# A change to a kernel

A Trainium2 kernel in Tile. Each change is traced through the code before it is run; then its result is given, and at the end why.

## The inputs

From the reference program:

~~~python
D_MODEL = 1024
BATCH = 1
SEQ = 512
DEPTH = 2
N_EVEN = (DEPTH + 1) // 2
N_ODD = DEPTH // 2
HEAD_DIM = 64
D_CONV_A = D_MODEL // 2
N_FOX_HEADS = (D_MODEL // 2) // HEAD_DIM
D_FOX = N_FOX_HEADS * HEAD_DIM
SHORT_CONV_WIDTH = 3
CONFORMER_CONV_WIDTH = 31
BLOCK_Q = 128
_FF_RAW = -(-8 * D_MODEL // 3)
D_FF = -(-_FF_RAW // 256) * 256
RMS_EPS = 1e-6
LN_EPS = 1e-5
OFF_GB = 0
OFF_GC = OFF_GB + D_CONV_A
OFF_XA = OFF_GC + D_CONV_A
OFF_Q = OFF_XA + D_CONV_A
OFF_K = OFF_Q + D_FOX
OFF_V = OFF_K + D_FOX
OFF_F = OFF_V + D_FOX
D_IN_EVEN = OFF_F + N_FOX_HEADS
kernel_name = "hybrid_shortconv_fox_conformer_swiglu"
_drawn_inputs = setup_inputs
def setup_inputs(seed: int = 0) -> dict:
    key = jax.random.key(seed)
    ks = jax.random.split(key, 20)
    f32 = jnp.float32
    nrm = lambda k, shape, s: (jax.random.normal(k, shape, f32) * s)
    gain = lambda k, shape: 1.0 + 0.05 * jax.random.normal(k, shape, f32)
    return {
        "x": jax.random.normal(ks[0], (BATCH, SEQ, D_MODEL), f32),
        "norm_mix_pre": gain(ks[1], (DEPTH, D_MODEL)),
        "norm_mix_post": gain(ks[2], (DEPTH, D_MODEL)),
        "norm_ffn_pre": gain(ks[3], (DEPTH, D_MODEL)),
        "norm_ffn_post": gain(ks[4], (DEPTH, D_MODEL)),
        "w_in": nrm(ks[5], (N_EVEN, D_MODEL, D_IN_EVEN), D_MODEL ** -0.5),
        "b_forget": 1.0 + 3.0 * jax.random.uniform(ks[6], (N_EVEN, N_FOX_HEADS), f32),
        "w_short_conv": nrm(ks[7], (N_EVEN, SHORT_CONV_WIDTH, D_CONV_A), SHORT_CONV_WIDTH ** -0.5),
        "w_out": nrm(ks[8], (N_EVEN, D_CONV_A + D_FOX, D_MODEL), (D_CONV_A + D_FOX) ** -0.5),
        "w_pw1": nrm(ks[9], (N_ODD, D_MODEL, 2 * D_MODEL), D_MODEL ** -0.5),
        "b_pw1": nrm(ks[10], (N_ODD, 2 * D_MODEL), 0.02),
        "w_dw": nrm(ks[11], (N_ODD, CONFORMER_CONV_WIDTH, D_MODEL), CONFORMER_CONV_WIDTH ** -0.5),
        "b_dw": nrm(ks[12], (N_ODD, D_MODEL), 0.02),
        "ln_g": gain(ks[13], (N_ODD, D_MODEL)),
        "ln_b": nrm(ks[14], (N_ODD, D_MODEL), 0.02),
        "w_pw2": nrm(ks[15], (N_ODD, D_MODEL, D_MODEL), D_MODEL ** -0.5),
        "b_pw2": nrm(ks[16], (N_ODD, D_MODEL), 0.02),
        "w_ffn_in": nrm(ks[17], (DEPTH, D_MODEL, 2 * D_FF), D_MODEL ** -0.5),
        "w_ffn_out": nrm(ks[18], (DEPTH, D_FF, D_MODEL), D_FF ** -0.5),
    }
def setup_inputs(seed=0):
    import zlib
    import numpy as np
    out = dict(_drawn_inputs(seed))
    spreads = {}
    factors = {'b_pw1': 4.777, 'ln_b': 5.17, 'b_pw2': 3.138}
    for name, (base, spread) in spreads.items():
        noise = np.random.default_rng([zlib.crc32(name.encode()), seed]).standard_normal(out[name].shape)
        drawn = base * np.exp(spread * noise) if base else spread * noise
        out[name] = __import__('jax').numpy.asarray(drawn.astype(out[name].dtype))
    for name, factor in factors.items():
        out[name] = (out[name] * factor).astype(out[name].dtype)
    return out
~~~

## The kernel

This version passes the check below. Parts that the changes do not touch are left out, as marked.

~~~python
import numpy as np
import concourse.bass as bass
import concourse.tile as tile
from concourse import mybir
from concourse.masks import make_identity
F32 = mybir.dt.float32
FR = mybir.dt.float32r
I32 = mybir.dt.int32
AF = mybir.ActivationFunctionType
ALU = mybir.AluOpType
AX = mybir.AxisListType
P = 128
T = 512
D = 1024
NK = D // P
NF = 22
ROUNDS = ((0, 5), (5, 10), (10, 16), (16, 22))
CLASSIC = 4
TB = T // P
HT = T // 2
NH = 8
HD = 64
TAPS = 31
STAT0 = 5
STAT1 = 15
GATES = 45
LAG = 3
LEAD = 8
FILL = 3.35
FILL_LAST = 1.1
MIXF0 = 0
MIXF1 = 3
MIXF2 = 0
POST0 = (4, 4, 5, 5)
POST1 = (11, 13, 19, 18)
AP0 = (5, 3, 4)
AP1 = (10, 10, 10)
BP0 = (4, 5, 5)
BP1 = (12, 11, 11)
LATE0 = (3, 6, 4)
LATE1 = (13, 12, 10)
AFTER = (3, 5, 5, 6, 6, 6, 7)
FIRST = 1
MEANP = 6
# ... lines 45 to 50 left out
WIDE = 2
WARM = 10
SHIFTS = (3, 6, 5, 5, 6, 5, 6)
BUILD = ('PPPPPDPP', 'PPAPDDPA', 'APPPADDD', 'PPPPPPPD', 'PPAPDDDD', 'PDPDDDPP', 'PPPPPPPD')
Q = P // 4
LAST_TAPS = 20
POOL_POST = (0, 1, 3, 5)
POOL_MEAN = (1, 2, 3, 4, 5)
# ... lines 59 to 62 left out
PAD = TAPS - 1
RMS_EPS = 1e-6
LN_EPS = 1e-5
NEG = -3.0e38
BANKS = {"g": 4, "s": 2, "p": 1, "o": 1}
V_MIX_PRE = 0
V_MIX_POST = V_MIX_PRE + 16
V_FFN_PRE = V_MIX_POST + 16
V_FFN_POST = V_FFN_PRE + 16
V_SC = V_FFN_POST + 16
V_PW1 = V_SC + 12
V_DW = V_PW1 + 16
V_BDW = V_DW + 8 * TAPS
V_LNG = V_BDW + 8
V_LNB = V_LNG + 8
V_PW2 = V_LNB + 8
V_BF = V_PW2 + 8
NV = V_BF + 1
def trunk(tc, x, vec, bands, w_xa, w_in, w_v, w_f, w_out, w_fi, w_fo, w_p1, w_p2, out):
    nc = tc.nc
    act = nc.scalar.activation
    tt = nc.vector.tensor_tensor
# ... lines 85 to 87 left out
    with tc.tile_pool(name="sb", bufs=1) as sb, tc.tile_pool(
        name="ps", bufs=1, space=bass.MemoryType.PSUM
    ) as pp, tc.tile_pool(name="dr", bufs=1, space=bass.MemoryType.DRAM) as dr:
        uid = [0]
        def alloc(tag, shape=(P, T), dt=F32, bufs=1):
            uid[0] += 1
            return sb.tile(list(shape), dt, name=f"{tag}_{uid[0]}", tag=tag, bufs=bufs)
        def psum(tag="g", shape=(P, T)):
            uid[0] += 1
            return pp.tile(list(shape), F32, name=f"p{tag}_{uid[0]}", tag=f"p{tag}", bufs=BANKS[tag])
        def slot(i, shape=(P, T), dt=FR):
            return alloc(f"z{i}", shape, dt)
        chunks = []
        def add(name, ap, spare=None):
            chunks.append((name, ap, spare))
        for c in range(4):
            add("xa", w_xa[:, 2 * c : 2 * c + 2])
        for c in range(4):
            add("v", w_v[:, 2 * c : 2 * c + 2])
        for m in range(16):
            add("in", w_in[:, m])
        for m in range(NK):
            add("out", w_out[:, m])
        def add_ffn(l):
            for p0, p1 in ROUNDS:
                for p in range(p0, p1):
                    if p < CLASSIC:
                        for s in range(2):
                            add("fi", w_fi[:, l, p, s], s if p == 0 else None)
                    else:
                        add("fs", (w_fi[:, l, p, 0], w_fi[:, l, p, 1]))
                for c in range(p0, p1):
                    add("fo", w_fo[:, l, c])
        add_ffn(0)
        for i in range(NK):
            for s in range(2):
                add("p1", w_p1[:, i, s], s if i == 0 else None)
        for m in range(NK):
            add("p2", w_p2[:, m])
        add_ffn(1)
        count = {}
        pool_split = {(n, i) for n, w in (("p1", SPLIT1), ("p2", SPLIT2), ("in", SPLIT3), ("out", SPLIT4)) for i, c in enumerate(w) if c == "P"}
        split = []
        cursor = [0]
        spares = [None]
        def ensure(n, pieces=1):
            while len(split) < min(n, len(chunks)):
                name, ap, spare = chunks[len(split)]
                if name == "fs":
                    split.append((name, combine(*ap), None))
                    continue
                count[name] = count.get(name, -1) + 1
                raw = alloc("wr", (P, D), F32, 2)
                if spare is None:
                    h = alloc("wh", (P, D), FR, 5)
                    l = alloc("wl", (P, D), FR, 5)
                else:
                    if spare == 0:
                        spares[0] = alloc("pth", (P, 2560), FR), alloc("ptl", (P, 2560), FR)
                    h, l = (t[:, spare * D : (spare + 1) * D] for t in spares[0])
                a = ap.shape[1]
                r3 = raw.rearrange("p (a b) -> p a b", a=a)
                for i in range(pieces):
                    cs = slice(i * D // pieces, (i + 1) * D // pieces)
                    ps = slice(i * a // pieces, (i + 1) * a // pieces)
                    nc.sync.dma_start(r3[:, ps], ap[:, ps])
                    act(h[:, cs], raw[:, cs], AF.Copy)
                    eng = nc.gpsimd if (name, count[name]) in pool_split else nc.vector
                    eng.tensor_tensor(out=l[:, cs], in0=raw[:, cs], in1=h[:, cs], op=ALU.subtract)
                split.append((name, h, l))
        combined = [0]
        def combine(top, bottom):
            i = combined[0]
            combined[0] += 1
            a1 = alloc("wr", (P, D), F32, 2)
            a2 = alloc(("pth", "ptl")[i % 2], (P, 2560), F32)
            s4 = slot(12 + i % 2, dt=F32)
            nc.sync.dma_start(a2[:, :D], bottom)
            nc.sync.dma_start(a1, top)
            hs, ls = ([alloc(n, (P, D), FR, 5) for _ in range(4)] for n in ("wh", "wl"))
            pool = nc.gpsimd.tensor_tensor
            def half(i, src, eng=nc.vector):
                n = src.shape[1]
                act(hs[i][:, :n], src, AF.Copy)
                eng.tensor_tensor(out=ls[i][:, :n], in0=src, in1=hs[i][:, :n], op=ALU.subtract)
            s1, s2, s32 = a2[:, D : D + T], a2[:, D + 2 * T :], a2[:, D + T :]
            pool(out=s1, in0=a2[:, :T], in1=a2[:, T:D], op=ALU.add)
            half(0, a1)
            pool(out=s32.rearrange("p (a b) -> p a b", a=2),
                 in0=a2[:, : 2 * D].rearrange("p (a b) -> p a b", a=2)[:, :, :T],
                 in1=a1[:, :T].unsqueeze(1).to_broadcast([P, 2, T]), op=ALU.add)
            half(1, a2[:, T : D + T])
            half(2, s32)
            tt(out=s4, in0=s2, in1=a1[:, T:], op=ALU.add)
            half(3, s4, nc.gpsimd)
            return {n: tuple(v[i // 2][:, i % 2 * T : (i % 2 + 1) * T] for v in (hs, ls))
                    for i, n in enumerate(("a11", "a12", "a22", "s1", "s3", "s2", "s4"))}
        def take(name, ahead=2):
            i = cursor[0]
            cursor[0] += 1
            ensure(i + 1 + ahead)
            assert split[i][0] == name, (split[i][0], name)
            return split[i][1], split[i][2]
        def blk(w, i):
            return w[0][:, i * P : (i + 1) * P], w[1][:, i * P : (i + 1) * P]
        def mm3(ps, wt, xt, first, last):
            wh, wl = wt
            xh, xl = xt
            mm(ps, wh, xh, start=first, stop=False)
            mm(ps, wh, xl, start=False, stop=False)
            mm(ps, wl, xh, start=False, stop=last)
# ... lines 199 to 206 left out
        def col(i, n=1):
            return vecs[:, i : i + n]
        class Sums:
            def __init__(self):
                self.tile = None
                self.n = [0, 0]
                self.only = [None, None]
            @property
            def acc(self):
                if self.tile is None:
                    self.tile = alloc("acc", bufs=2)
                return self.tile
            def room(self, hf, pool=False):
                if self.n[hf] == 0:
                    return self.acc[:, hf * HT : (hf + 1) * HT]
                return alloc("sqp" if pool else "sq", (P, HT), F32, 2)
            def put(self, hf, t, last, eng=None):
                if self.n[hf]:
                    acc = self.acc[:, hf * HT : (hf + 1) * HT]
                    eng = nc.vector if last else eng or nc.gpsimd
                    eng.tensor_tensor(out=acc, in0=acc, in1=t, op=ALU.add)
                elif last:
                    self.only[hf] = t
                self.n[hf] += 1
            def square(self, hf, src, last, eng=None, **extra):
                t = self.room(hf)
                act(t, src, AF.Square, **extra)
                self.put(hf, t, last, eng)
            def square_pool(self, hf, src, last):
                t = self.room(hf, True)
                nc.gpsimd.tensor_tensor(out=t, in0=src, in1=src, op=ALU.mult)
                self.put(hf, t, last)
            def cols(self, hf, tag="p"):
                ps = psum(tag, (P, 2))
                a = self.only[hf]
                if a is None:
                    a = self.acc[:, hf * HT : (hf + 1) * HT]
                for j in range(2):
                    mm(ps[:, j : j + 1], a[:, j * P : (j + 1) * P], ones[:, 0:1], start=j == 0, stop=j == 1)
                return ps
        def weave(units, inserts=()):
            todo = list(inserts)
            n = 0
            while todo and todo[0][0] <= 0:
                todo.pop(0)[1]()
            for _ in units:
                n += 1
                while todo and todo[0][0] <= n:
                    todo.pop(0)[1]()
            for _, f in todo:
                f()
        def newton(a, minus_half_a, n):
            y = alloc("st_y", (P, 4), F32, 3)[:, :n]
            u = alloc("st_u", (P, 4), F32, 3)[:, :n]
            ts(out=y.bitcast(I32), in0=a.bitcast(I32), scalar1=-0.5, scalar2=float(0x5F3759DF),
               op0=ALU.mult, op1=ALU.add)
            for _ in range(3):
                for j in range(n):
                    js = slice(j, j + 1)
                    stt(out=u[:, js], in0=y[:, js], scalar=minus_half_a[:, js], in1=y[:, js],
                        op0=ALU.mult, op1=ALU.mult)
                stt(out=y, in0=u, scalar=1.5, in1=y, op0=ALU.add, op1=ALU.mult)
            return y
        def rsqrt_cols(sums, n, scale, eps):
            a = alloc("st_a", (P, 4), F32, 3)[:, :n]
            b = alloc("st_b", (P, 4), F32, 3)[:, :n]
            if not isinstance(eps, float):
                stt(out=a, in0=sums, scalar=scale, in1=eps, op0=ALU.mult, op1=ALU.add)
                ts(out=b, in0=a, scalar1=-0.5, scalar2=None, op0=ALU.mult)
                return newton(a, b, n)
            ts(out=a, in0=sums, scalar1=scale, scalar2=eps, op0=ALU.mult, op1=ALU.add)
            ts(out=b, in0=sums, scalar1=-0.5 * scale, scalar2=-0.5 * eps, op0=ALU.mult, op1=ALU.add)
            return newton(a, b, n)
        def spread(*cols, tag="s"):
            ps = psum(tag)
            for j, c in enumerate(cols):
                mm(ps[:, j * P : (j + 1) * P], c.to_broadcast([P, P]), ident, start=True, stop=True)
            return ps
        def each(t, n):
            return [t[:, j : j + 1] for j in range(n)]
# ... lines 287 to 296 left out
        def x_tiles():
            return ([alloc(f"xh{k}", dt=FR) for k in range(NK)],
                    [alloc(f"xl{k}", dt=FR) for k in range(NK)])
# ... lines 300 to 312 left out
        tt(out=wf[:, :, 4], in0=wf3, in1=wf[:, :, 0], op=ALU.subtract)
        R, R2 = alloc("R"), slot(23, dt=F32)
        rcol = alloc("rcol", (P, 4), F32)
        def stats0():
            for hf in range(2):
                nc.vector.tensor_copy(rcol[:, 2 * hf : 2 * hf + 2], rsqrt_cols(sums.cols(hf, "o"), 2, 1.0 / D, RMS_EPS))
        def stats1():
            act(R, spread(*each(rcol, 4)), AF.Copy)
            tt(out=R2, in0=R, in1=R, op=ALU.mult)
        def gemm(name, done):
            w = take(name)
            ps = psum("g")
            for k in range(NK):
                mm3(ps, blk(w, k), (xh[k], xl[k]), k == 0, k == NK - 1)
                if k == NK - 1:
                    done(ps)
                yield
        xa, cv, ya, y = [None] * 4, [None] * 4, [None] * 4, [None] * 4
        def first():
            ps = [psum("g") for _ in range(4)]
            for k in range(NK):
                if k % 2 == 0:
                    w = take("xa")
                for m in range(4):
                    mm3(ps[m], blk(w, k % 2 * 4 + m), (xh[k], xl[k]), k == 0, k == NK - 1)
                    yield
            for m in range(4):
                xa[m] = slot(2 * m, dt=F32)
                act(xa[m], ps[m], AF.Copy)
        def ev_gc(i, ps):
            u = slot(24 + i % 2, (P, T + PAD), F32)
            t = alloc("t", bufs=3)
            nc.gpsimd.memset(u[:, :2], 0.0)
            tt(out=t, in0=ps, in1=xa[i], op=ALU.mult)
            tt(out=u[:, 2 : T + 2], in0=t, in1=R2, op=ALU.mult)
            c = alloc(f"m{i}")
            ts(out=c, in0=u[:, 0:T], scalar1=col(V_SC + 3 * i), scalar2=None, op0=ALU.mult)
            stt(out=c, in0=u[:, 1 : T + 1], scalar=col(V_SC + 3 * i + 1), in1=c, op0=ALU.mult, op1=ALU.add)
            stt(out=c, in0=u[:, 2 : T + 2], scalar=col(V_SC + 3 * i + 2), in1=c, op0=ALU.mult, op1=ALU.add)
            cv[i] = c
        def ev_gb(i, ps):
            t = alloc("t", bufs=3)
            tt(out=t, in0=ps, in1=R, op=ALU.mult)
            tt(out=t, in0=t, in1=cv[i], op=ALU.mult)
            yh, yl = slot(2 * i), slot(2 * i + 1)
            act(yh, t, AF.Copy)
            tt(out=yl, in0=t, in1=yh, op=ALU.subtract)
            ya[i] = (yh, yl)
        def chain(*gens):
            for g in gens:
                yield from g
        gate = {}
        def forget():
            pf = gate["p"] = psum("p")
            for k in range(NK):
                w = wf[:, k].rearrange("p a b -> p (a b)")
                mm(pf[: 5 * NH], w, xh[k], start=k == 0, stop=False)
                mm(pf[: 5 * NH], w, xl[k], start=False, stop=k == NK - 1)
                yield
        def gate_rows():
# ... lines 373 to 387 left out
            gate["dram"] = dr.tile([NH, T], F32, name="cdram")
            nc.sync.dma_start(gate["dram"], ncf)
            gate["c"] = cf
        def gate_cols():
            pt = psum("p")
            for b in range(TB):
                nc.tensor.transpose(pt[:, b * NH : (b + 1) * NH], gate["c"][:, b * P : (b + 1) * P], ident[:NH, :NH])
            gate["cols"] = alloc("ccol", (P, TB * NH), F32)
            nc.vector.tensor_copy(gate["cols"], pt[:, : TB * NH])
        v = []
        def values():
            pv = [psum("g") for _ in range(TB)]
            for c in range(4):
                w = take("v")
                for j in range(2):
                    k = 2 * c + j
                    wh, wl = w[0][:, j * T : (j + 1) * T], w[1][:, j * T : (j + 1) * T]
                    for b in range(TB):
                        bs = slice(b * P, (b + 1) * P)
                        mm(pv[b], xh[k][:, bs], wh, start=k == 0, stop=False)
                        mm(pv[b], xh[k][:, bs], wl, start=False, stop=False)
                        mm(pv[b], xl[k][:, bs], wh, start=False, stop=k == NK - 1)
                        yield
            for b in range(TB):
                v4 = []
                for j in range(2):
                    w = slot(8 + 2 * b + j)
                    w4 = w.rearrange("p (e s d) -> p e s d", e=4, s=2)
                    p4 = pv[b][:, j * HT : (j + 1) * HT].rearrange("p (e d) -> p e d", e=4)
                    act(w4[:, :, 0], p4, AF.Copy, scale=rcol[:, b : b + 1])
                    stt(out=w4[:, :, 1], in0=p4, scalar=rcol[:, b : b + 1], in1=w4[:, :, 0],
                        op0=ALU.mult, op1=ALU.subtract)
                    v4.append(w)
                v.append(v4)
# ... lines 422 to 440 left out
        def blocks(t, e, b):
            if e == 0:
                return t.rearrange("p (r j) -> p r j", j=512)[:, 0 : b + 1, b * P : (b + 1) * P]
            return t.rearrange("p (r j) -> p r j", j=640)[:, 3 - b : 4, (b + 1) * P : (b + 2) * P]
        STEPS = [(b, e) for b in reversed(range(TB)) for e in range(2)]
        bias, prob, pts = {}, {}, {}
        def biases(i):
            for e in range(2):
                hd = 2 * i + e
                nb = alloc(f"h{e}")
                nc.scalar.dma_start(nb, gate["dram"][hd : hd + 1, :].partition_broadcast(P))
                nm = alloc(f"h{2 + e}")
                nc.gpsimd.affine_select(
                    out=nm.rearrange("p (b j) -> p b j", b=TB), in_=nb.rearrange("p (b j) -> p b j", b=TB),
                    compare_op=ALU.is_ge, fill=NEG, base=0, pattern=[[0, TB], [-1, P]], channel_multiplier=1)
                bias[i, e] = nb, nm
# ... lines 457 to 482 left out
        def turn(i, j):
            b, e = STEPS[j]
            n = (b + 1) * P
            s = prob.pop((i, j))
            pt = psum("p")
            for c in range(b + 1):
                o = c if e == 0 else b - c
                nc.tensor.transpose(pt[:, o * P : (o + 1) * P], s[:, c * P : (c + 1) * P], ident)
            p3 = pt[:, :n].rearrange("p (r j) -> p r j", j=P)
            th, tl = pts[i]
            act(blocks(th, e, b), p3, AF.Copy)
            tt(out=blocks(tl, e, b), in0=p3, in1=blocks(th, e, b), op=ALU.subtract)
# ... lines 495 to 514 left out
        def many(ev, idx):
            return chain(*(gemm("in", lambda ps, i=i: ev(i, ps)) for i in idx))
        def norm_known():
            stats1()
            gate_rows()
        weave(first())
        weave(chain(forget(), values()), [(STAT0, stats0), (STAT1, norm_known), (GATES, gate_cols)])
        def gemm_qk(i, j):
            return gemm("in", lambda ps: ev_qk(i, j, ps))
        wo, po = [], []
        def out_first():
            for m in range(4):
                wo.append(take("out"))
                po.append(psum("g"))
                for k in range(4):
                    mm3(po[m], blk(wo[m], k), ya[k], k == 0, False)
                    yield
        weave(chain(gemm_qk(0, 0), gemm_qk(0, 1)))
# ... lines 533 to 538 left out
        def filling(n):
            owed[0] += n
            while owed[0] >= 1:
                owed[0] -= 1
                next(fill, None)
        filling(LEAD)
        steps = 4 * len(STEPS)
        for g in range(steps + LAG + 1):
            if g < steps:
# ... lines 548 to 561 left out
        class Boundary:
            def __init__(self, gpost, gpre, bias=None, kept=(), before=None):
                self.before, self.eps = before, {}
                self.gpost, self.gpre, self.bias = gpost, gpre, bias
                self.s = list(kept) + [alloc(f"m{m}") for m in range(len(kept), NK)]
                self.sums = Sums()
                self.cols = {}
                if gpre is not None:
                    self.x = x_tiles()
                    self.R = alloc("R")
            def evict(self, m, ps, c0, cn, part=None):
                cs = slice(c0, c0 + cn)
                extra = {} if self.bias is None else {"bias": col(self.bias + m)}
                src = ps
                with tc.high_priority():
                    if part is not None:
                        tt(out=self.s[m][:, cs], in0=ps, in1=part[:, cs], op=ALU.add)
                        src = self.s[m][:, cs]
                        extra = {}
                    for c in range(c0, c0 + cn, HT):
                        self.sums.square(c // HT, src[:, c - c0 : c - c0 + HT], m == NK - 1, **extra)
                    if part is None:
                        act(self.s[m][:, cs], ps, AF.Identity if extra else AF.Copy, **extra)
            def post0(self, hf):
                eps = RMS_EPS if self.before is None else self.before.eps[hf]
                self.cols[hf] = rsqrt_cols(self.sums.cols(hf), 2, 1.0 / D, eps)
            def post1(self, hf):
                cs = slice(hf * HT, (hf + 1) * HT)
                if hf == 0 and self.gpre is not None:
                    self.pre = Sums()
                rp = spread(*each(self.cols[hf], 2))[:, :HT]
                for k in range(NK):
                    t = alloc("t", bufs=3)[:, :HT] if self.gpre is None and k % 2 else alloc("tb", (P, HT), F32, 2)
                    stt(out=t, in0=self.s[k][:, cs], scalar=col(self.gpost + k), in1=rp, op0=ALU.mult, op1=ALU.mult)
                    if self.gpre is None:
                        if k % 2 == 0:
                            o = alloc(f"x{'hl'[hf]}{k}", (P, 2, HT))
                        eng = nc.gpsimd if hf and k in POOL_POST else nc.vector
                        eng.tensor_tensor(out=o[:, k % 2], in0=hin[k][:, cs], in1=t, op=ALU.add)
                        if k % 2:
                            (nc.sync if k % 4 == 1 else nc.scalar).dma_start(out[:, k - 1 : k + 1, cs], o)
                    else:
                        tt(out=hin[k][:, cs], in0=hin[k][:, cs], in1=t, op=ALU.add)
                        g = col(self.gpre + k)
                        act(self.x[0][k][:, cs], hin[k][:, cs], AF.Copy, scale=g)
                        stt(out=self.x[1][k][:, cs], in0=hin[k][:, cs], scalar=g, in1=self.x[0][k][:, cs],
                            op0=ALU.mult, op1=ALU.subtract)
                        self.pre.square_pool(hf, hin[k][:, cs], k == NK - 1)
            def pre0(self, hf):
                sums = self.pre.cols(hf)
                self.cols[hf] = rsqrt_cols(sums, 2, 1.0 / D, RMS_EPS)
                self.eps[hf] = alloc(f"st_eps{hf}", (P, 4), F32)[:, :2]
                ts(out=self.eps[hf], in0=sums, scalar1=RMS_EPS / D, scalar2=RMS_EPS * RMS_EPS, op0=ALU.mult, op1=ALU.add)
            def pre1(self, hf):
                act(self.R[:, hf * HT : (hf + 1) * HT], spread(*each(self.cols[hf], 2))[:, :HT], AF.Copy)
            def steps(self, name, hf):
                return lambda: getattr(self, name)(hf)
        class Stream:
            def __init__(self, name, have=()):
                self.name, self.have = name, list(have)
            def __getitem__(self, i):
                while len(self.have) <= i // 8:
                    self.have.append(take(self.name))
                return blk(self.have[i // 8], i % 8)
        def rows(st, nk, rhs, ms, evict, base=0):
            for m in ms:
                ps = psum("g")
                for k in range(nk):
                    mm3(ps, st[(m - base) * nk + k], rhs[k], k == 0, k == nk - 1)
                    if k == nk - 1:
                        evict(m, ps, 0, T)
                    yield
        def half_rows(st, nk, rhs, ms, hf, evict, base=0):
            cs = slice(hf * HT, (hf + 1) * HT)
            for m in ms:
                ps = psum("g")[:, :HT]
                for k in range(nk):
                    mm3(ps, st[(m - base) * nk + k], (rhs[k][0][:, cs], rhs[k][1][:, cs]),
                        k == 0, k == nk - 1)
                    if k == nk - 1:
                        evict(m, ps, hf * HT, HT)
                    yield
        def quads(w4, xt, hf, evict):
            cs = slice(hf * HT, (hf + 1) * HT)
            pb = [psum("g", (P, 2, HT)) for _ in range(2)]
            for lo in range(2):
                for k in range(NK):
                    for m in range(4):
                        wh, wl = blk(w4[m], k)
                        ps = pb[m // 2][:, m % 2]
                        if lo == 0:
                            mm(ps, wh, xt[0][k][:, cs], start=k == 0 and m % 2 == 0, stop=False)
                            mm(ps, wl, xt[0][k][:, cs], start=False, stop=False)
                        else:
                            mm(ps, wh, xt[1][k][:, cs], start=False, stop=k == NK - 1 and m % 2 == 1)
                    if lo and k == NK - 1:
                        evict(pb, hf * HT, HT)
                    yield
        def pairs(name, bd, lo, hi, evict):
            xh, xl = bd.x
            for p in range(lo, hi):
                ps = []
                for j in range(2):
                    w = take(name)
                    ps.append(psum("g"))
                    for k in range(NK):
                        mm3(ps[j], blk(w, k), (xh[k], xl[k]), k == 0, k == NK - 1)
                        if j == 1 and k == NK - 1:
                            evict(p, ps[0], ps[1], bd.R, 0, T)
                        yield
# ... lines 672 to 676 left out
            def ready(hf):
                bd.pre1(hf)
                for p in range(2):
                    evict(p, held[hf][p][:, 0], held[hf][p][:, 1], bd.R, hf * HT, HT)
# ... lines 681 to 685 left out
        def glu_room(g, p):
            i = p - max(r[0] for r in ROUNDS if r[0] <= p)
            if i not in g or g[i][0] != p:
                g[i] = (p, slot(2 * i), slot(2 * i + 1))
            return g[i][1:]
        def glu_evict(g):
            def evict(p, pg, pu, R, c0, cn):
                cs = slice(c0, c0 + cn)
                gh, gl = glu_room(g, p)
                tg = alloc("t", bufs=3)[:, :cn]
                tu = alloc("t", bufs=3)[:, :cn]
                tt(out=tg, in0=pg, in1=R[:, cs], op=ALU.mult)
                act(tg, tg, AF.Silu)
                tt(out=tu, in0=pu, in1=tg, op=ALU.mult)
                act(gh[:, cs], tu, AF.Copy)
                tt(out=gl[:, cs], in0=tu, in1=gh[:, cs], op=ALU.subtract)
            return evict
        def strassen_x(bd, gpre):
            res = []
            for k in range(NK // 2):
# ... lines 706 to 710 left out
                pool = nc.gpsimd.tensor_tensor
                pool(out=t1, in0=a[:, HT:], in1=a[:, :HT], op=ALU.subtract)
                tt(out=t2, in0=b[:, HT:], in1=t1, op=ALU.subtract)
                h12, l12, h3 = (slot(14 + 3 * k + i, (P, 2, HT)) for i in range(3))
                f12 = t12.rearrange("p (a b) -> p a b", a=2)
                act(h12, f12, AF.Copy)
                pool(out=t3, in0=a[:, HT:], in1=b[:, HT:], op=ALU.subtract)
                pool(out=t4, in0=b[:, :HT], in1=t2, op=ALU.subtract)
                tt(out=l12, in0=f12, in1=h12, op=ALU.subtract)
                act(h3[:, 0], t3, AF.Copy)
                tt(out=h3[:, 1], in0=t3, in1=h3[:, 0], op=ALU.subtract)
                res.append({"t1": (h12[:, 0], l12[:, 0]), "t2": (h12[:, 1], l12[:, 1]), "t3": (h3[:, 0], h3[:, 1]), "t4": t4})
                for n, c, hf in (("b11", k, 0), ("b21", k + 4, 0), ("b22", k + 4, 1)):
                    res[k][n] = tuple(v[c][:, hf * HT : (hf + 1) * HT] for v in bd.x)
            return res
        def strassen_last(bd, xs):
            for k in range(NK // 2):
                t4 = xs[k]["t4"]
                h4, l4 = xs[k]["t4"] = tuple(v[k][:, HT:] for v in bd.x)
                act(h4, t4, AF.Copy)
                tt(out=l4, in0=t4, in1=h4, op=ALU.subtract)
        def strassen(xs, R, g, p):
            w = take("fs", 1)[0]
            def product(a, b):
                ps = psum("g")[:, :HT]
                for j in range(4):
                    js = slice(j * P, (j + 1) * P)
                    mm3(ps, (w[a][0][:, js], w[a][1][:, js]), xs[j][b], j == 0, j == 3)
                return ps
            gh, gl = glu_room(g, p)
            tg, tu, u23 = alloc("t", bufs=3), alloc("t", bufs=3), alloc("acc", bufs=2)
            p1, p5 = alloc("sq", (P, HT), F32, 2), alloc("sqp", (P, HT), F32, 2)
            lo, hi = slice(0, HT), slice(HT, T)
            act(p1, product("a11", "b11"), AF.Copy)
            yield
            act(p5, product("s1", "t1"), AF.Copy)
            yield
            tt(out=u23[:, lo], in0=product("s2", "t2"), in1=p1, op=ALU.subtract)
            yield
            tt(out=tg[:, lo], in0=product("a12", "b21"), in1=p1, op=ALU.add)
            yield
            tt(out=u23[:, hi], in0=product("s3", "t3"), in1=u23[:, lo], op=ALU.add)
            nc.gpsimd.tensor_tensor(out=tu.rearrange("p (a b) -> p a b", a=2),
                                    in0=u23.rearrange("p (a b) -> p a b", a=2),
                                    in1=p5.unsqueeze(1).to_broadcast([P, 2, HT]), op=ALU.add)
            yield
            tt(out=tg[:, hi], in0=product("s4", "b22"), in1=tu[:, lo], op=ALU.subtract)
            nc.gpsimd.tensor_tensor(out=tg, in0=tg, in1=R, op=ALU.mult)
            act(tg, tg, AF.Silu)
            yield
            tt(out=tu[:, lo], in0=product("a22", "t4"), in1=u23[:, hi], op=ALU.add)
            tt(out=tu, in0=tu, in1=tg, op=ALU.mult)
            act(gh, tu, AF.Copy)
            tt(out=gl, in0=tu, in1=gh, op=ALU.subtract)
            yield
        def ffn(pre, g, late, gpost, gpre):
            evict = glu_evict(g)
            xs = []
            weave(pairs("fi", pre, 2, CLASSIC, evict), late + [(late[-1][0], lambda: xs.extend(strassen_x(pre, pre.gpre)))])
            strassen_last(pre, xs)
            part = {m: alloc(f"m{m}") for m in range(NK)}
            def first(m, ps, c0, cn):
                act(part[m], ps, AF.Copy)
            def more(m, ps, c0, cn):
                tt(out=part[m], in0=ps, in1=part[m], op=ALU.add)
            for r, (p0, p1) in enumerate(ROUNDS):
                weave(chain(*(strassen(xs, pre.R, g, p) for p in range(max(p0, CLASSIC), p1))))
                st, rhs = Stream("fo"), [g[i][1:] for i in range(p1 - p0)]
                if r < len(ROUNDS) - 1:
                    weave(rows(st, p1 - p0, rhs, range(NK), more if r else first))
            bd = Boundary(gpost, gpre, kept=part.values(), before=pre)
            def done(m, ps, c0, cn):
                bd.evict(m, ps, c0, cn, part[m])
            weave(rows(st, p1 - p0, rhs, range(WIDE), done))
            return bd, lambda hf: half_rows(st, p1 - p0, rhs, range(WIDE, NK), hf, done)
        hin = [alloc(f"h{k}") for k in range(NK)]
        for k in range(NK):
            nc.gpsimd.dma_start(hin[k], x[:, k])
        bd = Boundary(V_MIX_POST, V_FFN_PRE)
        for k in range(4, NK):
            for m in range(4):
                mm3(po[m], blk(wo[m], k), y[k], False, k == NK - 1)
                if k == NK - 1:
                    bd.evict(m, po[m], 0, T)
        st = Stream("out", wo)
        g = {}
        late = cross(0, bd, lambda hf: half_rows(st, NK, y, range(4, NK), hf, bd.evict), "fi", glu_evict(g))
        bd, tail = ffn(bd, g, late, V_FFN_POST, V_MIX_PRE + 8)
        vt = [None] * NK
        uu = {}
        last = NK - 1
        room = slot(16, (P, Q + 2 * LAST_TAPS), FR)
        wsh, wsl = room[:, Q : Q + LAST_TAPS], room[:, Q + LAST_TAPS :]
        wlast = col(V_DW + last * TAPS, LAST_TAPS)
        act(wsh, wlast, AF.Copy)
        tt(out=wsl, in0=wlast, in1=wsh, op=ALU.subtract)
        wsh, wsl = wsh.bitcast(F32), wsl.bitcast(F32)
        picks = room.bitcast(F32)[:, :Q]
        nc.vector.tensor_reduce(out=picks, in_=ident.rearrange("p (q c) -> p c q", q=4), axis=AX.X, op=ALU.add)
        band = slot(17, (P, bands.shape[1]), F32)
        nc.gpsimd.dma_start(band, bands)
        phased, blocks4 = {}, {}
        def phases_of(u, i):
            uf = slot(24 + i % 2, (P, 4, T // 4), F32)
            act(uf, u[:, PAD:].rearrange("p (t f) -> p f t", f=4), AF.Copy)
            mem = dr.tile([P, 4, T // 4], F32, name=f"uf{i}")
            nc.sync.dma_start(mem, uf)
            n = SHIFTS[i] - 1
            up = slot((19, 22, 23)[i % 3], (P, 4, n + T // 4), F32)
            nc.gpsimd.memset(up[:, :, :n], 0.0)
            m4 = mem.rearrange("(g c) f t -> f c g t", g=4)
            for f in range(4):
                nc.sync.dma_start(up[f * Q : (f + 1) * Q, :, n:], m4[f])
            phased[i] = up
        def bands_of(i):
# ... lines 826 to 829 left out
            for n in range(SHIFTS[i]):
# ... lines 831 to 836 left out
                else:
                    eng = nc.gpsimd if BUILD[i][n] == "P" else nc.vector
                    eng.tensor_tensor(out=w3, in0=picks.unsqueeze(1).to_broadcast([P, 16, Q]),
                                      in1=b.unsqueeze(2).to_broadcast([P, 16, Q]), op=ALU.mult)
                res.append(w)
            blocks4[i] = res
        def phase_taps(i):
            n = SHIFTS[i]
            a, b = alloc(f"m{i % 2}"), alloc(f"m{3 + 2 * (i % 2)}")
            mem = dr.tile([4, Q, 4, P], F32, name=f"ct{i}")
            pc = psum("op"[i % 2])
            for g in range(4):
                gs = slice(g * P, (g + 1) * P)
                for k in range(n):
                    mm(pc[:, gs], blocks4[i][k][:, gs], phased[i][:, g, n - 1 - k : n - 1 - k + P],
# ... lines 852 to 854 left out
            for g in range(4):
                nc.sync.dma_start(mem[g].rearrange("c f t -> f c t"), a[:, g * P : (g + 1) * P])
            nc.sync.dma_start(b, mem.rearrange("g c f t -> (g c) (f t)"))
            phased[i] = b.rearrange("p (f t) -> p t f", f=4)
        def w_col(i, j):
            return col(V_DW + i * TAPS + j)
        def vector_taps(i, res):
            u, a, n = uu[i], psum("s"), TAPS - 1 - 4 * (SHIFTS[i] - 1)
            first = 0
            if mean and i not in POOL_MEAN:
                act(a, mean[0], AF.Identity, bias=col(V_BDW + i))
            else:
                act(a, u[:, :T], AF.Identity, scale=w_col(i, 0), bias=col(V_BDW + i))
                first = 1
            for j in range(first, n):
                stt(out=a if j < n - 1 else res, in0=u[:, j : j + T], scalar=w_col(i, j), in1=a,
                    op0=ALU.mult, op1=ALU.add)
        diags, ends = [], []
        def diag():
            big = alloc("pth", (P, 2560), FR), alloc("ptl", (P, 2560), FR)
            for j in range(LAST_TAPS):
                dh, dl = (b[:, j * P : (j + 1) * P] for b in big)
                act(dh, ident, AF.Copy, scale=wsh[:, j : j + 1])
                act(dl, ident, AF.Copy, scale=wsl[:, j : j + 1])
                diags.append((dh, dl))
        def last_start(u):
            uh, ul = slot(22, (P, T + PAD)), slot(25, (P, T + PAD))
            act(uh, u, AF.Copy)
            tt(out=ul, in0=u, in1=uh, op=ALU.subtract)
            a, b = alloc("z18"), alloc("m7")
            act(a, mean[0], AF.Identity, bias=col(V_BDW + last))
            for cs in HALVES:
                act(b[:, cs], u[:, LAST_TAPS + cs.start : LAST_TAPS + cs.stop], AF.Copy, scale=w_col(last, LAST_TAPS))
            ends.extend((uh, ul, a, b))
        def last_taps(cs, pc):
            uh, ul = ends[:2]
            for j in range(LAST_TAPS):
                js = slice(j + cs.start, j + cs.stop)
                mm3(pc, diags[j], (uh[:, js], ul[:, js]), j == 0, j == LAST_TAPS - 1)
                yield
        def last_vector_taps(cs):
            a, b = ends[2:]
            for j in range(LAST_TAPS + 1, TAPS):
                o = (b, a)[(j - LAST_TAPS) % 2][:, cs]
                stt(out=o, in0=uu[last][:, j + cs.start : j + cs.stop], scalar=w_col(last, j), in1=o,
                    op0=ALU.mult, op1=ALU.add)
            tt(out=a[:, cs], in0=a[:, cs], in1=b[:, cs], op=ALU.add)
# ... lines 902 to 919 left out
        HALVES = [slice(hf * HT, (hf + 1) * HT) for hf in range(2)]
# ... lines 921 to 924 left out
        def add_in(sums, c, last=False):
            if sums.n[0] == 0 and not last:
                nc.gpsimd.tensor_copy(sums.acc, c)
                sums.n = [1, 1]
            else:
                for hf, cs in enumerate(HALVES):
                    sums.put(hf, c[:, cs], last)
        def square_in(c, last=False):
            for hf, cs in enumerate(HALVES):
                lsq.square(hf, c[:, cs], last)
        def mean0():
            for hf in range(2):
                ts(out=mc[:, 2 * hf : 2 * hf + 2], in0=lsum.cols(hf, "g"), scalar1=1.0 / (FIRST * P), scalar2=None,
                   op0=ALU.mult)
        def mean1():
            ps = spread(*each(mc, TB), tag="g")
            m = alloc("m2")
            act(m, ps, AF.Copy, scale=-1.0)
            mean.append(m)
            for k in range(NK):
                if vt[k] is not None:
                    tt(out=vt[k], in0=vt[k], in1=ps, op=ALU.subtract)
                    if k >= FIRST:
                        add_in(lres, vt[k])
                    square_in(vt[k])
        def conv(i):
# ... lines 951 to 953 left out
            yield from phase_taps(i)
            c3, r3, m3 = (v.rearrange("p (t f) -> p t f", f=4) for v in (c, res, mean[0] if shifted else res))
            if shifted and i in POOL_MEAN:
                nc.gpsimd.tensor_tensor(out=c3, in0=phased[i], in1=m3, op=ALU.add)
                tt(out=c, in0=c, in1=res, op=ALU.add)
            else:
                tt(out=c3, in0=phased[i], in1=r3, op=ALU.add)
            vt[i] = c
            if i < FIRST:
# ... lines 963 to 965 left out
            if shifted:
                square_in(c, i == last - 1)
        late = cross(1, bd, tail, "p1", glu)
        weave(pairs("p1", bd, 2, 3, glu), late)
        for p in range(3, NK):
            if p == last:
                diag()
            weave(pairs("p1", bd, p, p + 1, glu), [(MEAN0, mean0), (MEAN1, mean1)] if p == MEANP else ())
            for i in range(last):
                if AFTER[i] == p:
# ... lines 976 to 979 left out
        def conv_half(hf):
            cs = HALVES[hf]
            last_vector_taps(cs)
            pc = psum("g")[:, :HT]
            yield from last_taps(cs, pc)
            c = vt[last][:, cs]
            tt(out=c, in0=pc, in1=ends[2][:, cs], op=ALU.add)
            lsq.square(hf, c, True)
            lres.put(hf, c, True)
        def norm0(hf):
# ... lines 990 to 995 left out
            for j in range(2):
                js = slice(j, j + 1)
                stt(out=a[:, js], in0=dm[:, js], scalar=d[:, js], in1=a[:, js], op0=ALU.mult, op1=ALU.add)
            ts(out=b, in0=a, scalar1=-0.5, scalar2=None, op0=ALU.mult)
# ... lines 1000 to 1002 left out
        def norm1(hf):
            cs = slice(hf * HT, (hf + 1) * HT)
            r, dm = norm[hf]
            rs = spread(*each(r, 2), *each(dm, 2))
            for k in range(NK):
                t = alloc("t", bufs=3)[:, :HT]
                tt(out=t, in0=vt[k][:, cs], in1=rs[:, :HT], op=ALU.mult)
                tt(out=t, in0=t, in1=rs[:, HT:], op=ALU.add)
                act(t, t, AF.Silu, scale=col(V_LNG + k), bias=col(V_LNB + k))
                act(yt[0][k][:, cs], t, AF.Copy)
                tt(out=yt[1][k][:, cs], in0=t, in1=yt[0][k][:, cs], op=ALU.subtract)
        yt = x_tiles()
        weave(conv_half(0))
# ... lines 1016 to 1018 left out
        def ev4(pb, c0, cn):
            for m in range(4):
                bd.evict(m, pb[m // 2][:, m % 2], c0, cn)
        weave(quads(w4, yt, 0, ev4), [(PN0, lambda: norm0(1)), (PN1, lambda: norm1(1))])
        weave(quads(w4, yt, 1, ev4))
        st = Stream("p2")
        yt = list(zip(*yt))
        g = {}
        late = cross(2, bd, lambda hf: half_rows(st, NK, yt, range(4, NK), hf, bd.evict, 4), "fi", glu_evict(g))
        bd, tail = ffn(bd, g, late, V_FFN_POST + 8, None)
        weave(tail(0))
        weave(tail(1), [(POST0[3], bd.steps("post0", 0)), (POST1[3], bd.steps("post1", 0))])
        bd.post0(1)
        bd.post1(1)
def _tiles(w):
    k, m = w.shape
    return w.reshape(k // P, P, m // P, P).transpose(1, 2, 0, 3)
def _cols(v):
    return v.reshape(-1, P).T
def kernel(**inputs):
    import concourse.bacc as _bacc
    from concourse.bass_utils import run_bass_kernel_spmd as _run
    a = {k: np.asarray(v) for k, v in inputs.items()}
    nc = _bacc.Bacc("TRN2", target_bir_lowering=False, num_devices=1)
    win = a["w_in"][0]
    gb, gc, xa = (_tiles(win[:, i * 512 : (i + 1) * 512]) for i in range(3))
    q, k = (_tiles(win[:, 1536 + i * 512 : 2048 + i * 512]) for i in range(2))
    order = [q[:, 0], k[:, 0]]
    for i, (c0, c1) in enumerate(((gc, gc), (gc, gc), (gb, gb))):
        order += [q[:, i + 1], c0[:, 2 * i % 4], k[:, i + 1], c1[:, 2 * i % 4 + 1]]
    order += [gb[:, 2], gb[:, 3]]
    fi, fo = [], []
    for l in range(2):
        t = _tiles(a["w_ffn_in"][l])
        fi.append(t.reshape(P, 2, NF, NK, P).transpose(0, 2, 1, 3, 4))
        t = _tiles(a["w_ffn_out"][l])
        fo.append(np.concatenate([t[:, :, a:b].reshape(P, b - a, NK, P) for a, b in ROUNDS], axis=1))
    p1 = _tiles(a["w_pw1"][0]).reshape(P, 2, NK, NK, P).transpose(0, 2, 1, 3, 4)
    sc = a["w_short_conv"][0].reshape(3, 4, P).transpose(2, 1, 0).reshape(P, 12)
    dw = a["w_dw"][0].reshape(TAPS, NK, P).transpose(2, 1, 0).reshape(P, NK * TAPS)
    taps = np.concatenate([a["w_dw"][0], np.zeros((4, D), a["w_dw"].dtype)]).reshape(TAPS + 4, NK, 4, Q)
    bands = []
    for i, n in enumerate(SHIFTS):
        for k in range(n):
            j = TAPS - 1 - 4 * k + np.arange(4)[:, None] - np.arange(4)
            j = np.where((j >= TAPS) | (j < TAPS - 4 * n + 3), TAPS, j)
            bands.append(taps[j, i].transpose(0, 3, 2, 1).reshape(P, 16))
    bf = np.zeros((P, 1), a["b_forget"].dtype)
    bf[:NH, 0] = a["b_forget"][0]
    vec = np.concatenate(
        [_cols(a["norm_mix_pre"]), _cols(a["norm_mix_post"]), _cols(a["norm_ffn_pre"]), _cols(a["norm_ffn_post"]),
         sc, _cols(a["b_pw1"]), dw, _cols(a["b_dw"]), _cols(a["ln_g"]), _cols(a["ln_b"]), _cols(a["b_pw2"]), bf],
        axis=1)
    arrays = {
        "x": a["x"][0].T.reshape(NK, P, T).transpose(1, 0, 2),
        "vec": vec,
        "bands": np.concatenate(bands, axis=1),
        "w_xa": xa.transpose(0, 2, 1, 3).reshape(P, NK, 512),
        "w_in": np.stack(order, axis=1),
        "w_v": win[:, 2560:3072].reshape(NK, P, 512).transpose(1, 0, 2),
        "w_f": win[:, 3072:].reshape(NK, P, NH).transpose(1, 0, 2).reshape(P, NK * NH),
        "w_out": _tiles(a["w_out"][0]),
        "w_fi": np.stack(fi, axis=1),
        "w_fo": np.stack(fo, axis=1),
        "w_p1": p1,
        "w_p2": _tiles(a["w_pw2"][0]),
    }
    arrays = {k: np.ascontiguousarray(v) for k, v in arrays.items()}
    args = [
        nc.dram_tensor(k, v.shape, mybir.dt.from_np(v.dtype), kind="ExternalInput").ap() for k, v in arrays.items()
    ]
    args.append(nc.dram_tensor("out", (P, NK, T), F32, kind="ExternalOutput").ap())
# ... lines 1091 to 1093 left out
    r = _run(nc, [arrays], core_ids=[0])
    return np.ascontiguousarray(r.results[0]["out"].transpose(1, 0, 2).reshape(D, T).T)[None]
~~~

## The check

Each version is built for the chip and then run in the instruction-level simulator with its race detector on. The run must end, and the outputs must be finite and agree with the reference within bounds. A version can fail by a data race, a semaphore race, a deadlock, NaN or inf, wrong values, a read of memory that it has not written, or a refusal by the build. The simulator fills memory that was never written with NaN and refuses most reads of bytes that still belong to an earlier tile. Tile gives a tile its slot at its first write; tiles of one tag take their slots in the order in which the code first writes them, while other ready work may be reordered; a deadlock over slots is found when the kernel is built.

## Change 1, to the kernel above

~~~diff
--- before.py
+++ after.py
@@ -14,7 +14,8 @@
 D = 1024
 NK = D // P
 NF = 22
-ROUNDS = ((0, 5), (5, 10), (10, 16), (16, 22))
+HALF = NF // 2
+ROUNDS = ((0, 5), (5, 11), (11, 16), (16, 22))
 CLASSIC = 4
 TB = T // P
 HT = T // 2
@@ -116,8 +117,15 @@
                             add("fi", w_fi[:, l, p, s], s if p == 0 else None)
                     else:
                         add("fs", (w_fi[:, l, p, 0], w_fi[:, l, p, 1]))
-                for c in range(p0, p1):
-                    add("fo", w_fo[:, l, c])
+                half = w_fo[:, l, p0 // HALF].rearrange("p c k m -> p (c k) m")
+                n = p1 - p0
+                for c in range(n):
+                    parts = []
+                    for m in range(8 * c // n, (8 * c + 7) // n + 1):
+                        lo, hi = max(m * n, 8 * c), min(m * n + n, 8 * c + 8)
+                        at = m * HALF + p0 % HALF - m * n
+                        parts.append((lo - 8 * c, hi - 8 * c, half[:, lo + at : hi + at]))
+                    add("fo", parts)
         add_ffn(0)
         for i in range(NK):
             for s in range(2):
@@ -145,6 +153,14 @@
                     if spare == 0:
                         spares[0] = alloc("pth", (P, 2560), FR), alloc("ptl", (P, 2560), FR)
                     h, l = (t[:, spare * D : (spare + 1) * D] for t in spares[0])
+                if name == "fo":
+                    r3 = raw.rearrange("p (a b) -> p a b", a=8)
+                    for lo, hi, part in ap:
+                        nc.sync.dma_start(r3[:, lo:hi], part)
+                    act(h, raw, AF.Copy)
+                    tt(out=l, in0=raw, in1=h, op=ALU.subtract)
+                    split.append((name, h, l))
+                    continue
                 a = ap.shape[1]
                 r3 = raw.rearrange("p (a b) -> p a b", a=a)
                 for i in range(pieces):
@@ -1052,7 +1068,7 @@
         t = _tiles(a["w_ffn_in"][l])
         fi.append(t.reshape(P, 2, NF, NK, P).transpose(0, 2, 1, 3, 4))
         t = _tiles(a["w_ffn_out"][l])
-        fo.append(np.concatenate([t[:, :, a:b].reshape(P, b - a, NK, P) for a, b in ROUNDS], axis=1))
+        fo.append(t.reshape(P, NK, 2, HALF, P).transpose(0, 2, 1, 3, 4).reshape(P, 2, HALF, NK, P))
     p1 = _tiles(a["w_pw1"][0]).reshape(P, 2, NK, NK, P).transpose(0, 2, 1, 3, 4)
     sc = a["w_short_conv"][0].reshape(3, 4, P).transpose(2, 1, 0).reshape(P, 12)
     dw = a["w_dw"][0].reshape(TAPS, NK, P).transpose(2, 1, 0).reshape(P, NK * TAPS)
~~~

### Trace

1. The diff, hunk by hunk.
 - Constants: `HALF = NF // 2` = 11 is new. `ROUNDS` becomes (0,5), (5,11), (11,16), (16,22), so the round sizes go from 5,5,6,6 to 5,6,5,6.
 - `add_ffn`: each "fo" chunk is now a list of (lo, hi, source AP) taken from a `half` view of `w_fo`.
 - `ensure`: a new branch for "fo" writes one `wr` tile with several DMAs on `nc.sync`, then `act` fills `h` and the vector engine fills `l`. Tags are `wr` (2), `wh` (5) and `wl` (5).
 - Host: `fo` is laid out by half instead of by round.
 - Indirectly affected: `glu_room` indices (tags z0 to z11), `Stream`, and the round loop in `ffn`.

2. Host layout. `_tiles` of the (2816, 1024) weight gives t of shape (128, 8, 22, 128), axes (row in block, m, k block, column). The new `t.reshape(P, NK, 2, HALF, P)` splits 22 into 2×11, the transpose gives (P, 2, 8, 11, P), and the reshape to (P, 2, 11, 8, P) keeps flat order. Within one half, flat block m*11 + kk therefore holds output tile m and k block half*11 + kk. `np.stack(fo, axis=1)` gives (P, 2, 2, 11, 8, P), six dims like `w_fi`. The element count is unchanged: 2·11·8 = 176 = 22·8.

3. Device view. `w_fo[:, l, p0 // HALF]` drops two dims, leaving (P, 11, 8, P), and `rearrange("p c k m -> p (c k) m")` merges adjacent contiguous dims into (P, 88, P). p0 = 0, 5, 11, 16 gives halves 0, 0, 1, 1 and `p0 % HALF` = 0, 5, 0, 5. No round straddles a half: 0+5, 5+6, 0+5 and 5+6 all stay within 11.

4. Does every chunk hold the blocks `Stream` expects? `rows` reads `st[m * nk + k]`, which is block i%8 of chunk i//8, so chunk c must hold flat positions 8c to 8c+7, with position i meaning m = i//n and k = i%n. The source should be m*11 + p0%11 + (i − m*n), and `lo + at` with `at = m * HALF + p0 % HALF - m * n` is that value.
 - Round 0, n=5, c=0: m runs 0..1. m=0: lo 0, hi 5, source 0:5. m=1: lo 5, hi 8, at 6, source 11:14, which is m=1, k 0..2. Correct.
 - Round 0, c=1: m runs 1..3. Positions 8–9 come from 14:16, 10–14 from 22:27 (at 12), 15 from 33:34 (at 18). The raw ranges are 0:2, 2:7, 7:8; all eight are covered once.
 - Round 1, n=6, c=2: m runs 2..3. m=2: positions 16–17, at 22+5−12 = 15, source 31:33, which is m=2 (22), k blocks 9 and 10. m=3: positions 18–23, at 33+5−18 = 20, source 38:44, k blocks 5..10. Correct.
 - Round 3, last chunk c=5: m runs 6..7. m=6: 40–41, at 66+5−36 = 35, source 75:77. m=7: 42–47, at 77+5−42 = 40, source 82:88. This ends exactly at 88, within bounds.
 - Round 2, last chunk c=4, n=5: m runs 6..7. Positions 32–34 come from 68:71 (at 36), 35–39 from 77:82 (at 42). In bounds.
 The mapping holds.

5. Does the `ensure` branch see a list where an AP is assumed? The branch lies after the allocation of `raw`, `h` and `l` and before `a = ap.shape[1]`, and ends with `continue`, so `.shape` is never taken of the list. `spare` is None for "fo", so `h` and `l` come from `wh` and `wl`. The branch assigns lo, hi and part only; the parameter `n` in the while condition is untouched. In `add_ffn`, the new `n`, `m`, `half`, `lo` and `hi` are locals, and `l` is not reassigned. The lists are built eagerly, so no late binding arises.

6. Is any byte of `raw` read before it is written? By step 4 the parts of a chunk tile 0:8 completely; `r3` is (P, 8, 128) over all 1024 columns. Each DMA pairs (P, hi−lo, 128) with (P, hi−lo, 128), float32 on both sides, so no cast is asked of an `nc.sync` DMA. The last dim is 128 floats, contiguous, and the outer dim is 128 partitions.

7. Can `act(h, raw, AF.Copy)` start after only one of up to three DMAs? The Trainium skill says DMAs on one queue do not complete in order. All the writes are to the same Tile tile and the read covers all columns; Tile records a read-after-write on each writer and emits the waits. The DMAs write disjoint columns, so their mutual order is immaterial. Reuse of the `wr` slot waits for the readers of its former tile, which were the copy and subtraction, or a combine's readers.

8. Engine choice for the subtraction. Before, the engine was gpsimd only if (name, count) was in `pool_split`, whose names are p1, p2, in and out. "fo" was always on vector, so `tt` changes nothing. Operands are SBUF and the shapes are equal at (128, 1024).

9. Does the activation side follow the new rounds? `glu_room` takes i = p − start: p=10 gives 5 (z10, z11), p=11 gives 0, p=15 gives 4, p=21 gives 5. `rhs = [g[i][1:] for i in range(p1 - p0)]` in round 1 takes p=5..10; in round 2 indices 0..4 are replaced by p=11..15 while the stale g[5] is not included; in round 3 g[5] has p=16+5=21 because `g[i][0] != p` forces a new tile. So each product pairs k block p with its own activation.

10. z10 and z11 are now taken one round earlier. Could an earlier holder still be live? The printed earlier holder is `values` (slots 8 to 15), read by attention before the ffn. Inside `ffn`, `combine` uses z12/z13 and `strassen_x` uses z14 up to 25. The conformer's holders in omitted lines cannot be checked, but the gated rounds come after `norm1` has consumed `vt`, and round 2 needed the same tags in the same layer before. The release in round 1 comes from rows reading rhs, ahead of round 3 in program order. No cycle appears.

11. Slots of `wh`/`wl`. The take order per round is still the fs entries, then n "fo" chunks; `take("fo")` looks two ahead. A round of 6 followed by fs and a round of 5 followed by fs both have the same form as earlier rounds. The last round remains n=6: after `WIDE` = 2 rows, `half_rows` reads blocks 12..47, chunks 1..5, which are five tiles against five buffers, unchanged. The parity of `combined` does not depend on the rounds.

12. PSUM accumulation: groups go from 5 to 6 steps in round 1 and 6 to 5 in round 2, with start at k == 0 and stop at k == nk−1. Partial sums use `first` for r = 0, `more` for r = 1 and 2, and `done` for the last round, so all 22 blocks are summed once.

13. Weighing. No fault was found. The riskiest new access is the multi-DMA fill of `raw` from the `half` view; it is closed by `at = m * HALF + p0 % HALF - m * n`, which matches the host's reshape, together with Tile's tracking of every write to `raw`. The forecast is a pass, with small doubt over omitted lines holding z10/z11.

Verdict before the run: it passes the check (chance of passing: 94 in 100).

### Result

The version passed the check. It also gave the right result on a Trainium2 chip.

## Why change 1 passed

A near version deadlocked:

~~~text
DeadlockException: Deadlock detected!
Tile z25_1021_3245 (needed by I-3247, InstMemset from kernel.py::348) is waiting for a slot of tag 'z25' of pool 'sb' (bufs=1); all of that tag's slots are held by z25_952_2926.
Tile h1_958_2948 (needed by I-2949, InstDMACopy from kernel.py::454) is waiting for a slot of tag 'h1' of pool 'sb' (bufs=1); all of that tag's slots are held by h1_901_2698.
Tile wh_65_239 (needed by I-242, InstActivation from kernel.py::157) is waiting for a slot of tag 'wh' of pool 'sb' (bufs=5); all of that tag's slots are held by wh_50_194, wh_53_203, wh_56_212, wh_59_221, wh_62_230.
[cut]
~~~

From that version to this one (the hunks that bear on the fault; 2 others are left out):

~~~diff
--- before.py
+++ after.py
@@ -119,7 +119,12 @@
                         add("fs", (w_fi[:, l, p, 0], w_fi[:, l, p, 1]))
                 half = w_fo[:, l, p0 // HALF].rearrange("p c k m -> p (c k) m")
-                for m in range(NK):
-                    at = m * HALF + p0 % HALF
-                    add("fo", half[:, at : at + p1 - p0])
+                n = p1 - p0
+                for c in range(n):
+                    parts = []
+                    for m in range(8 * c // n, (8 * c + 7) // n + 1):
+                        lo, hi = max(m * n, 8 * c), min(m * n + n, 8 * c + 8)
+                        at = m * HALF + p0 % HALF - m * n
+                        parts.append((lo - 8 * c, hi - 8 * c, half[:, lo + at : hi + at]))
+                    add("fo", parts)
         add_ffn(0)
         for i in range(NK):
@@ -149,8 +154,16 @@
                         spares[0] = alloc("pth", (P, 2560), FR), alloc("ptl", (P, 2560), FR)
                     h, l = (t[:, spare * D : (spare + 1) * D] for t in spares[0])
-                a, n = ap.shape[1], ap.shape[1] * ap.shape[2]
-                r3 = raw[:, :n].rearrange("p (a b) -> p a b", a=a)
+                if name == "fo":
+                    r3 = raw.rearrange("p (a b) -> p a b", a=8)
+                    for lo, hi, part in ap:
+                        nc.sync.dma_start(r3[:, lo:hi], part)
+                    act(h, raw, AF.Copy)
+                    tt(out=l, in0=raw, in1=h, op=ALU.subtract)
+                    split.append((name, h, l))
+                    continue
+                a = ap.shape[1]
+                r3 = raw.rearrange("p (a b) -> p a b", a=a)
                 for i in range(pieces):
-                    cs = slice(i * n // pieces, (i + 1) * n // pieces)
+                    cs = slice(i * D // pieces, (i + 1) * D // pieces)
                     ps = slice(i * a // pieces, (i + 1) * a // pieces)
                     nc.sync.dma_start(r3[:, ps], ap[:, ps])
~~~

The easiest break is in `ensure(n, pieces=1)`, whose loop tests `len(split) < min(n, len(chunks))` afresh each trip. The passing "fo" branch never assigns `n`; it ends in `continue`, and the other path cuts with `D`. The near version wrote `a, n = ap.shape[1], ap.shape[1] * ap.shape[2]`, which rebinds the bound to 1024 on the first ordinary chunk, so the first call traces the loading of every chunk ahead of all the work that uses them.

The message agrees. `wh_50` to `wh_65` are steps of 3 (`wr`, `wh`, `wl`), and `h1_901` and `z25_952` carry numbers far beyond them, as if all loads were named first.

A likely cycle: `values` writes z12/z13, but those tags are first written by `combine`, whose input `a1` needs a `wr` slot queued behind the chunk of `wh_65`. One of the four "g" banks then stays held, the attention that reads these slots waits, and the `in` weights are not all consumed. The message does not print that chain. The rule comes from the stated slot order and the code.

A second hazard (not run separately): with one chunk per m, the last round's `half_rows` keeps m = 2..7, six chunks, against five `wh` buffers. Packed chunks leave 1..5, exactly five.

The trace in hindsight. The forecast was right. Step 5 decided it: "the parameter n in the while condition is untouched" is the exact property whose loss deadlocked the near version. Step 11 also closed the other risk: blocks 12..47 lie in chunks 1..5, five tiles for five buffers. Step 5's words "The branch assigns lo, hi and part only" are false in the letter, since the branch also assigns `r3`; the slip is harmless, as no loop bound reads `r3`.

Step 10 is worded too widely: "the gated rounds come after `norm1` has consumed `vt`". That holds only for the second `ffn` call; the first is issued before any `conv` or `norm1`. Its doubt about z10/z11 rested partly on left-out lines; the simulator pass settles it for slots at build. The block arithmetic of step 4 recounts correctly, and the right result supports the mapping. The chip result was reported separately as right.

To carry over. When a change adds locals inside a loop that prefetches into rotating slots, check that none rebinds a name in the loop's bound. Then count the chunks that a later pass keeps against the buffers of their tag.
